# A change to a kernel

A Trainium2 kernel in raw Bass. Each change is traced through the code before it is run; then its result is given, and at the end why.

## The inputs

From the reference program:

~~~python
D_MODEL = 2048
BATCH = 1
SEQ = 256
DEPTH = 1
N_MIXERS = 2
N_A = (DEPTH + N_MIXERS - 1) // N_MIXERS
N_B = DEPTH // N_MIXERS
HEAD_DIM = 64
N_MAPS = D_MODEL // HEAD_DIM
DA_HEADS = N_MAPS // 2
DA_VDIM = 2 * HEAD_DIM
SW_Q_HEADS = N_MAPS
SW_KV_HEADS = 4
SW_WINDOW = 128
BLOCK = 128
NUM_BUCKETS = 32
MAX_DISTANCE = 128
D_FF = 5632
CONV_WIDTH = 3
EPS = 1e-6
kernel_name = "hybrid_diffattn_swa_sink_convffn"
_drawn_inputs = setup_inputs
def setup_inputs(seed: int = 0) -> dict:
    key = jax.random.key(seed)
    ks = jax.random.split(key, 23)
    def nrm(k, shape, scale):
        return jax.random.normal(k, shape, jnp.float32) * scale
    da_w = 2 * DA_HEADS * 2 * HEAD_DIM + DA_HEADS * DA_VDIM
    sw_w = (SW_Q_HEADS + 2 * SW_KV_HEADS) * HEAD_DIM
    return {
        "x": nrm(ks[0], (BATCH, SEQ, D_MODEL), 1.0),
        "rel_table": nrm(ks[1], (NUM_BUCKETS, N_MAPS), 0.5),
        "attn_norm_g": 1.0 + nrm(ks[2], (DEPTH, D_MODEL), 0.02),
        "ffn_norm_g": 1.0 + nrm(ks[3], (DEPTH, D_MODEL), 0.02),
        "da_w_qkv": nrm(ks[4], (N_A, D_MODEL, da_w), D_MODEL ** -0.5),
        "da_w_o": nrm(ks[5], (N_A, DA_HEADS * DA_VDIM, D_MODEL), (DA_HEADS * DA_VDIM) ** -0.5),
        "da_q_gain": 1.0 + nrm(ks[6], (N_A, HEAD_DIM), 0.02),
        "da_k_gain": 1.0 + nrm(ks[7], (N_A, HEAD_DIM), 0.02),
        "da_lam_q1": nrm(ks[8], (N_A, HEAD_DIM), 0.1),
        "da_lam_k1": nrm(ks[9], (N_A, HEAD_DIM), 0.1),
        "da_lam_q2": nrm(ks[10], (N_A, HEAD_DIM), 0.1),
        "da_lam_k2": nrm(ks[11], (N_A, HEAD_DIM), 0.1),
        "da_sub_gain": 1.0 + nrm(ks[12], (N_A, DA_VDIM), 0.02),
        "sw_w_qkv": nrm(ks[13], (N_B, D_MODEL, sw_w), D_MODEL ** -0.5),
        "sw_w_o": nrm(ks[14], (N_B, SW_Q_HEADS * HEAD_DIM, D_MODEL), (SW_Q_HEADS * HEAD_DIM) ** -0.5),
        "sw_q_gain": 1.0 + nrm(ks[15], (N_B, HEAD_DIM), 0.02),
        "sw_k_gain": 1.0 + nrm(ks[16], (N_B, HEAD_DIM), 0.02),
        "sw_sinks": nrm(ks[17], (N_B, SW_Q_HEADS), 1.0),
        "ffn_w_in": nrm(ks[18], (DEPTH, D_MODEL, 2 * D_FF), D_MODEL ** -0.5),
        "ffn_conv_w": nrm(ks[19], (DEPTH, CONV_WIDTH, 2 * D_FF), CONV_WIDTH ** -0.5),
        "ffn_conv_b": nrm(ks[20], (DEPTH, 2 * D_FF), 0.02),
        "ffn_w_out": nrm(ks[21], (DEPTH, D_FF, D_MODEL), D_FF ** -0.5),
    }
def setup_inputs(seed=0):
    import zlib
    import numpy as np
    out = dict(_drawn_inputs(seed))
    spreads = {}
    factors = {'ffn_norm_g': 4.816,
     'da_q_gain': 3.904,
     'da_k_gain': 4.201,
     'da_lam_k1': 8.0,
     'da_lam_q2': 8.0,
     'da_sub_gain': 4.448,
     'ffn_conv_b': 4.697}
    for name, (base, spread) in spreads.items():
        noise = np.random.default_rng([zlib.crc32(name.encode()), seed]).standard_normal(out[name].shape)
        drawn = base * np.exp(spread * noise) if base else spread * noise
        out[name] = __import__('jax').numpy.asarray(drawn.astype(out[name].dtype))
    for name, factor in factors.items():
        out[name] = (out[name] * factor).astype(out[name].dtype)
    return out
~~~

## The kernel

This version passes the check below. Parts that the changes do not touch are left out, as marked.

~~~python
from contextlib import ExitStack
import concourse.bass as bass
from concourse import mybir
F32 = mybir.dt.float32
F32R = mybir.dt.float32r
ALU = mybir.AluOpType
ACT = mybir.ActivationFunctionType
AX_X = mybir.AxisListType.X
P = 128
HEAD_DIM = 64
EPS = 1e-6
MASKED = -1e30
LAM_INIT = 0.2
BANK = 512
RAW_SLOTS = 8
SPLIT_SLOTS = 4
SUB = 1024
PE_PARTS = ("turn_qk", "score", "turn_probs", "values", "turn_o")
ACT_PARTS = ("store_qk", "store_qkT", "exps", "store_probsT", "square_o", "store_oT")
DVE_PARTS = ("store_v", "sum_qk", "norm_qk", "bias", "combine", "norm_o")
QKV_PLAN = dict(turn_qk=(4, 5), score=(5, 6), turn_probs=(9, 10), values=(10, 11), turn_o=(12, 13),
                store_qk=(2,), store_qkT=(7, 8), exps=(9, 10), store_probsT=(12, 13), square_o=(13, 14),
                store_oT=(15, 15),
                store_v=(2,), sum_qk=(3,), norm_qk=(5,), bias=(8, 9), combine=(10, 11), norm_o=(13, 14))
O_PLAN = dict(turn_qk=(3, 4), score=(4, 5), turn_probs=(7, 8), values=(8, 9), turn_o=(9, 11),
# ... lines 26 to 28 left out
def run_plan(plan, parts, step, functions):
    for j in range(2):
        for part in parts:
            if j < len(plan[part]) and plan[part][j] == step:
                functions[part](j)
def build_layer(nc, x, rel_table, bucket_onehot, attn_norm_g, ffn_norm_g, w_qkv, w_o, q_gain, k_gain,
                lam_q1, lam_k1, lam_q2, lam_k2, sub_gain, w_in, conv_w, conv_b, w_out, out):
    S, D = x.shape[1], x.shape[2]
    NB = S // P
    KC = D // P
    MAPS = D // HEAD_DIM
    HEADS = MAPS // 2
    VD = 2 * HEAD_DIM
    FF = w_out.shape[1]
    FC = FF // P
    BUCKETS = rel_table.shape[0]
    TAPS = conv_w.shape[1]
    assert (S, D, VD, TAPS) == (2 * P, 2048, P, 3)
    QKV_GROUPS = HEADS // 2
    QW = 2 * VD
    FFN_BLOCKS = 4
    FFN_GROUPS = FC // FFN_BLOCKS
    HALF = D // 2
    O_BASE = QKV_GROUPS * KC
    IN_BASE = O_BASE + 2 * HEADS
    OUT_BASE = IN_BASE + FFN_GROUPS * KC
    assert not (O_BASE % RAW_SLOTS or IN_BASE % RAW_SLOTS or OUT_BASE % RAW_SLOTS or KC % RAW_SLOTS)
    PIECES = KC // 4
    GROUP_RSTD = NB * 8
    TABLE_W = S + P
    BIAS_COPIES = 32
    CONV_STEP = 10
    with ExitStack() as ctx:
        def sb(name, shape, dt=F32):
            return ctx.enter_context(nc.sbuf_tensor(name, shape, dt))
        def sem(name):
            return ctx.enter_context(nc.semaphore(name))
        resid = sb("resid", [P, NB, D])
        act_hi = sb("act_hi", [P, KC, S], F32R)
        act_lo = sb("act_lo", [P, KC, S], F32R)
        weight_raw = sb("weight_raw", [P, RAW_SLOTS, SUB])
# ... lines 70 to 73 left out
        shared = sb("shared", [P, FC * S + D])
        pos_bias = shared[:, 0:MAPS * S].rearrange("p (m k) -> p m k", k=S)
        attn_out = shared[:, MAPS * S:MAPS * S + HEADS * S].rearrange("p (h t) -> p h t", t=S)
        hidden = shared[:, 0:FC * S].rearrange("p (c t) -> p c t", t=S)
        scaled = shared[:, FC * S:FC * S + D]
# ... lines 79 to 87 left out
        o_junk = work[:, 4864:5120]
        gain_all = work[:, 2048:2048 + D]
        norm_junk = work[:, 4096:5120]
        conv_rows = work[0:2 * FC, 0:(TAPS + 1) * P].rearrange("c (t p) -> c t p", p=P)
        onehot_sb = work[0:BUCKETS, 512:512 + S]
        bias_rows = work[0:MAPS, 768:768 + TABLE_W]
        pre_gate = work[:, 0:FFN_BLOCKS * S].rearrange("p (i t) -> p i t", t=S)
        pre_up = work[:, FFN_BLOCKS * S:2 * FFN_BLOCKS * S].rearrange("p (i t) -> p i t", t=S)
        head_out = sb("head_out", [P, 2, NB, VD])
        ident = sb("ident", [P, P])
        ones_row = sb("ones_row", [1, P])
        table_sb = sb("table_sb", [BUCKETS, MAPS])
        conv_cols = sb("conv_cols", [P, TAPS + 1, 2 * FC])
        gains = sb("gains", [P, 5])
        lam_vecs = sb("lam_vecs", [P, 4, HEAD_DIM])
        lam_prod = sb("lam_prod", [P, 2, HEAD_DIM])
        lam_dot = sb("lam_dot", [P, 2])
        lam_exp = sb("lam_exp", [P, 2])
        lam_diff = sb("lam_diff", [P, 1])
        neg_lam = sb("neg_lam", [P, 1])
        norm_sq = sb("norm_sq", [P, NB, 4])
# ... lines 109 to 122 left out
        psum = ctx.enter_context(nc.psum_tensor("psum", [P, 8, BANK], F32))
        ps_qkT = psum[:, 4, :]
        ps_o = psum[:, 4, 0:S].rearrange("p (b e) -> p b e", b=NB)
        ps_s1 = psum[:, 5:7, 0:S]
        ps_s0 = psum[:, 5:7, S:S + P]
        ps_pT = psum[:, 7, 0:3 * P].rearrange("p (c q) -> p c q", c=3)
        ps_oT = psum[:, 7, 0:S]
        bias_scratch = nc.dram_tensor("bias_scratch", [MAPS, TABLE_W], F32, kind="Internal").ap()
        bias_copies = nc.dram_tensor("bias_copies", [BIAS_COPIES, MAPS, TABLE_W], F32, kind="Internal").ap()
# ... lines 132 to 134 left out
        weights_used = sem("weights_used")
        chunk_hi_ready = sem("chunk_hi_ready")
        chunk_lo_ready = sem("chunk_lo_ready")
        x_landed = [sem(f"x_landed{i}") for i in range(2 * NB)]
        gain_landed = [sem("attn_gain_landed"), sem("ffn_gain_landed")]
        small_landed = sem("small_landed")
        conv_landed = sem("conv_landed")
        table_landed = sem("table_landed")
        ones_ready = sem("ones_ready")
        gain_spread = sem("gain_spread")
        gain_stored = sem("gain_stored")
        ident_zero = sem("ident_zero")
        ident_ready = sem("ident_ready")
        power_ready = sem("power_ready")
        mask_ready = sem("mask_ready")
        table_summed = sem("table_summed")
        table_stored = sem("table_stored")
        bias_written = sem("bias_written")
        bias_copied = sem("bias_copied")
        bias_landed = sem("bias_landed")
# ... lines 155 to 165 left out
        norm_hi_ready = sem("norm_hi_ready")
        norm_lo_ready = sem("norm_lo_ready")
        qk_summed = sem("qk_summed")
        qk_stored = sem("qk_stored")
# ... lines 170 to 209 left out
        def on_all(vector, n):
            return bass.AP(tensor=vector.tensor, offset=vector.offset, ap=[[0, P], [1, n]])
        def projection_banks(first):
            return [(first + 2 * b + c, b, c) for b in range(NB) for c in range(2)]
        O_FIRST_BANK = (0, 4)
        OUT_FIRST_BANK = (4, 0)
        def piece(q):
            i, b = divmod(q, NB)
            slot = q % 4
            return slice(4 * i, 4 * i + 4), slice(b * P, (b + 1) * P), 4 + slot, slice(slot * BANK, (slot + 1) * BANK)
        def store_half(eng, half):
            for i, (_, b, c) in enumerate(projection_banks(0)):
                eng.wait_ge(resid_added, (2 + half) * 2 * NB + i + 1)
                cols = slice(half * HALF + c * BANK, half * HALF + (c + 1) * BANK)
                eng.dma_start(result_rows[b][:, cols], resid[:, b, cols]).then_inc(out_landed[half], 16)
        block = ctx.enter_context(nc.Block())
        @block.sync
        def _(sp):
            def load(n, slot, dst_cols, src, first=False):
                if not first:
                    sp.wait_ge(lo_ready, n - RAW_SLOTS + 1)
                dst = weight_raw[:, slot, 0:dst_cols]
                if len(src.shape) == 3:
                    dst = dst.rearrange("p (s c) -> p s c", s=src.shape[1])
                sp.dma_start(dst, src).then_inc(raw_landed[slot], 16)
            def load_qkv(g, k, first=False):
                load(g * KC + k, k % RAW_SLOTS, 3 * QW, qkv_rows[k][:, :, bass.ds(g * QW, QW)], first)
            for b in range(NB):
                for i in range(2):
                    cols = slice(i * HALF, (i + 1) * HALF)
                    sp.dma_start(resid[:, b, cols], x_rows[b][:, cols]).then_inc(x_landed[NB * b + i], 16)
            for k in range(RAW_SLOTS):
                load_qkv(0, k, first=True)
            for t in range(TAPS):
                sp.dma_start(conv_rows[:, t, :], conv_w[0, t].rearrange("(c p) -> c p", p=P)).then_inc(conv_landed, 16)
            sp.dma_start(conv_rows[:, TAPS, :], conv_b[0].rearrange("(c p) -> c p", p=P)).then_inc(conv_landed, 16)
            for k in range(RAW_SLOTS, KC):
                load_qkv(0, k)
            with sp.Fori(1, QKV_GROUPS) as g:
                for k in range(KC):
                    load_qkv(g, k)
            for half in range(2):
                with sp.Fori(0, HEADS // RAW_SLOTS) as i:
                    for j in range(RAW_SLOTS):
                        load(O_BASE + half * HEADS + i * RAW_SLOTS + j, j, SUB,
                             o_rows[bass.ds(i * RAW_SLOTS + j, 1), half, :, :].squeeze(0))
                if half == 1:
                    sp.wait_ge(oT_stored, HEADS)
                    sp.dma_start(gain_all, on_all(ffn_norm_g, D)).then_inc(gain_landed[1], 16)
            with sp.Fori(0, FFN_GROUPS) as g:
                for k in range(KC):
                    load(IN_BASE + g * KC + k, k % RAW_SLOTS, SUB, in_rows[k][:, :, bass.ds(g * BANK, BANK)])
            with sp.Fori(0, FC // RAW_SLOTS) as i:
                for j in range(RAW_SLOTS):
                    load(OUT_BASE + i * RAW_SLOTS + j, j, SUB,
                         out_rows[bass.ds(i * RAW_SLOTS + j, 1), 0, :, :].squeeze(0))
            rest = FC % RAW_SLOTS
            for j in range(rest):
                load(OUT_BASE + FC - rest + j, j, SUB, out_rows[FC - rest + j, 0])
            for j in range(rest):
                load(OUT_BASE + FC + j, rest + j, SUB, out_rows[j, 1])
            with sp.Fori(0, FC // RAW_SLOTS) as i:
                for j in range(RAW_SLOTS):
                    load(OUT_BASE + FC + rest + i * RAW_SLOTS + j, j, SUB,
                         out_rows[bass.ds(i * RAW_SLOTS + j + rest, 1), 1, :, :].squeeze(0))
            store_half(sp, 1)
            for half in range(2):
                sp.wait_ge(out_landed[half], 2 * NB * 16)
        @block.gpsimd
        def _(pool):
            pool.memset(ones_row[:, :], 1.0).then_inc(ones_ready, 1)
            pool.memset(ident[:, :], 0.0).then_inc(ident_zero, 1)
            pool.memset(power[:, :], -0.5).then_inc(power_ready, 1)
            pool.memset(eps[:, :], EPS).then_inc(power_ready, 1)
            pool.memset(bias_rows[:, S:TABLE_W], MASKED).then_inc(mask_ready, 1)
            pool.wait_ge(ident_zero, 1)
            pool.affine_select(out=ident[:, :], in_=ident[:, :], compare_op=ALU.not_equal, fill=1.0, base=0,
                               pattern=[[-1, P]], channel_multiplier=1).then_inc(ident_ready, 1)
            pool.wait_ge(table_stored, 1)
            pool.wait_ge(mask_ready, 1)
            pool.dma_start(bias_scratch, bias_rows).then_inc(bias_written, 16)
            pool.wait_ge(bias_written, 16)
            pool.wait_ge(power_ready, 2)
            def norm_rstd_step(which, b):
                n = which * NB + b + 1
                pool.wait_ge(norm_summed, n)
                pool.tensor_tensor(norm_ms[:, b:b + 1], norm_sum[:, b:b + 1], eps[:, b:b + 1],
                                   ALU.add).then_inc(norm_ms_ready, 1)
                pool.wait_ge(norm_ms_ready, n)
                pool.tensor_tensor(norm_rstd[:, b:b + 1], norm_ms[:, b:b + 1], power[:, b:b + 1],
                                   ALU.pow).then_inc(norm_rstd_ready, 1)
            def attention_rstds(g):
                pool.wait_ge(qk_ss_ready, g + 1)
                pool.tensor_tensor(qk_ms[:, :], qk_ss[:, :], eps[:, :], ALU.add).then_inc(qk_ms_ready, 1)
                pool.wait_ge(qk_ms_ready, g + 1)
                pool.tensor_tensor(qk_rstd[:, :], qk_ms[:, :], power[:, :], ALU.pow).then_inc(qk_rstd_ready, 1)
                for j in range(2):
                    pool.wait_ge(o_squared, 2 * g + j + 1)
                    pool.tensor_tensor(o_ms[:, j, :], o_ss[:, j, :], eps[:, 0:NB],
                                       ALU.add).then_inc(o_ms_ready, 1)
                    pool.wait_ge(o_ms_ready, 2 * g + j + 1)
                    pool.tensor_tensor(o_rstd[:, j, :], o_ms[:, j, :], power[:, 0:NB],
                                       ALU.pow).then_inc(o_rstd_ready, 1)
            for b in range(NB):
                norm_rstd_step(0, b)
            pool.dma_start(bias_copies, bass.AP(tensor=bias_scratch.tensor, offset=0,
                                                ap=[[0, BIAS_COPIES], [TABLE_W, MAPS],
                                                    [1, TABLE_W]])).then_inc(bias_copied, 16)
            pool.wait_ge(bias_copied, 16)
            for first in range(0, P, BIAS_COPIES):
                pool.dma_start(pos_bias[first:first + BIAS_COPIES, :, :],
                               bass.AP(tensor=bias_copies.tensor, offset=P - 1 - first,
                                       ap=[[MAPS * TABLE_W - 1, BIAS_COPIES], [TABLE_W, MAPS],
                                           [1, S]])).then_inc(bias_landed, 16)
            for m in range(2):
                rows = slice(m * HEAD_DIM, (m + 1) * HEAD_DIM)
                pool.dma_start(gains[rows, 0:1], q_gain[0].rearrange("(d a) -> d a", a=1)).then_inc(small_landed, 16)
                pool.dma_start(gains[rows, 1:2], k_gain[0].rearrange("(d a) -> d a", a=1)).then_inc(small_landed, 16)
            pool.dma_start(gains[:, 3:4], sub_gain[0].rearrange("(d a) -> d a", a=1)).then_inc(small_landed, 16)
            for i, vec in enumerate((lam_q1, lam_k1, lam_q2, lam_k2)):
                pool.dma_start(lam_vecs[:, i, :], on_all(vec, HEAD_DIM)).then_inc(small_landed, 16)
            with pool.Fori(0, QKV_GROUPS) as g:
                attention_rstds(g)
            for b in range(NB):
                norm_rstd_step(1, b)
            store_half(pool, 0)
        @block.scalar
        def _(act):
            act.dma_start(table_sb[:, :], rel_table).then_inc(table_landed, 16)
            act.dma_start(onehot_sb, bucket_onehot).then_inc(table_landed, 16)
            act.dma_start(gain_all[0:1, :], attn_norm_g).then_inc(gain_landed[0], 16)
            def split_weights(n, slot, cols):
                act.wait_ge(raw_landed[slot % RAW_SLOTS], (n - slot % RAW_SLOTS) * (16 // RAW_SLOTS) + 16)
                if not (isinstance(n, int) and n < SPLIT_SLOTS):
                    act.wait_ge(weights_used, n - SPLIT_SLOTS + 1)
                act.activation(weight_hi[:, slot % SPLIT_SLOTS, 0:cols], weight_raw[:, slot % RAW_SLOTS, 0:cols],
                               ACT.Copy).then_inc(hi_ready, 1)
            def split_chunk(slot, src):
                act.activation(chunk_hi[:, slot % SPLIT_SLOTS, :], src, ACT.Copy).then_inc(chunk_hi_ready, 1)
            def norm_squares(n, b, piece, cols):
                if n:
                    act.wait_ge(norm_squared, n)
                act.activation(norm_junk[:, 0:cols.stop - cols.start], resid[:, b, cols], ACT.Square, scale=D ** -0.5,
                               accum_out=norm_sq[:, b, piece:piece + 1]).then_inc(norm_squared, 1)
            def norm_hi(which, q):
                chunks, tokens, bank, _ = piece(q)
                act.wait_ge(norm_turned, which * NB * PIECES + q + 1)
                act.activation(act_hi[:, chunks, tokens], psum[:, bank, :].rearrange("p (c t) -> p c t", t=P),
                               ACT.Copy).then_inc(norm_hi_ready, 1)
            def attention(g, step, plan):
                def store_qk(_):
                    for b in range(NB):
                        act.wait_ge(qk_summed, NB * g + b + 1)
                        act.activation(qk[:, b, :], psum[:, b, :], ACT.Copy).then_inc(qk_stored, 1)
                    act.wait_ge(qk_stored, NB * g + NB)
                    act.activation(qk_sq, qk.rearrange("p b c -> p (b c)"), ACT.Square,
                                   scale=HEAD_DIM ** -0.5).then_inc(qk_squared, 1)
                def store_qkT(j):
                    act.wait_ge(qk_turned, 2 * g + j + 1)
                    act.activation(qT[:, j, :], ps_qkT[:, 0:S], ACT.Copy, scale=gains[:, 2:3])
                    act.activation(kT[:, j, :], ps_qkT[:, S:2 * S], ACT.Copy).then_inc(qkT_stored, 1)
                def exps(j):
                    act.wait_ge(neg_max_ready, 2 * g + j + 1)
                    for m in range(2):
                        act.activation(scores1[:, j, m, :], scores1[:, j, m, :], ACT.Exp,
                                       bias=neg_max[:, j, 2 + m:3 + m], accum_out=exp_sum[:, j, 2 + m:3 + m])
                    for m in range(2):
                        ins = act.activation(scores0[:, j, m, :], scores0[:, j, m, :], ACT.Exp,
                                             bias=neg_max[:, j, m:m + 1], accum_out=exp_sum[:, j, m:m + 1])
                    ins.then_inc(exps_done, 1)
                def store_probsT(j):
                    act.wait_ge(probs_turned, 2 * g + j + 1)
                    act.activation(probsT[:, j, :, :], ps_pT, ACT.Copy).then_inc(probsT_stored, 1)
                def square_o(j):
                    act.wait_ge(values_summed, 2 * g + j + 1)
                    for b in range(NB):
                        ins = act.activation(o_junk[:, b * VD:(b + 1) * VD], ps_o[:, b, :], ACT.Square, scale=VD ** -0.5,
                                             accum_out=o_ss[:, j, b:b + 1])
                    ins.then_inc(o_squared, 1)
                def store_oT(j):
                    act.wait_ge(o_turned, 2 * g + j + 1)
                    act.activation(attn_out[:, bass.ds(2 * g + j, 1), :].squeeze(1), ps_oT, ACT.Copy,
                                   scale=gains[:, 4:5]).then_inc(oT_stored, 1)
# ... lines 393 to 395 left out
            def convolve(g, bank, first_bank):
# ... lines 397 to 400 left out
                for u in range(2):
                    i = 2 * bank + u
                    col = (FC if i >= FFN_BLOCKS else 0) + g * FFN_BLOCKS + i % FFN_BLOCKS
                    dst = (pre_gate if i < FFN_BLOCKS else pre_up)[:, i % FFN_BLOCKS, :]
                    ins = act.activation(dst, psum[:, first_bank + bank, u * S:(u + 1) * S], ACT.Identity,
                                         bias=conv_cols[:, TAPS, bass.ds(col, 1)],
                                         scale=conv_cols[:, TAPS - 1, bass.ds(col, 1)])
                ins.then_inc(conv_tap2, 1)
            def hidden_step(g, step, first_bank):
                if 2 <= step < 6:
                    convolve(g, step - 2, first_bank)
                if step == 6:
                    act.wait_ge(conv_done, 4 * g + 2)
                    act.activation(pre_gate, pre_gate, ACT.Silu).then_inc(gate_ready, 1)
# ... lines 415 to 418 left out
            norm_hi(0, 0)
            split_weights(0, 0, 3 * QW)
            split_weights(1, 1, 3 * QW)
            norm_hi(0, 1)
            split_weights(2, 2, 3 * QW)
            norm_hi(0, 2)
            norm_hi(0, 3)
            split_weights(3, 3, 3 * QW)
            for k in (4, 5):
                norm_hi(0, 2 * k - 4)
                norm_hi(0, 2 * k - 3)
                split_weights(k, k, 3 * QW)
            for k in range(6, KC):
                split_weights(k, k, 3 * QW)
                if k == CONV_STEP + 3:
                    act.wait_ge(conv_turned, 1)
                    act.activation(conv_cols[:, :, :],
                                   psum[:, 3, 0:(TAPS + 1) * 2 * FC].rearrange("p (t c) -> p t c", c=2 * FC),
                                   ACT.Copy).then_inc(conv_stored, 1)
            act.wait_ge(lam_step, 2)
            act.activation(lam_exp[:, :], lam_dot[:, :], ACT.Exp).then_inc(lam_exped, 1)
            act.wait_ge(bias_landed, P // BIAS_COPIES * 16)
            with act.Fori(1, QKV_GROUPS) as g:
                for k in range(KC):
                    split_weights(g * KC + k, k, 3 * QW)
                    attention(g - 1, k, QKV_PLAN)
            for h in range(HEADS):
# ... lines 446 to 450 left out
            for h in range(HEADS):
                split_weights(O_BASE + HEADS + h, h, SUB)
                split_chunk(h, attn_out[:, h, :])
                if 4 <= h < 4 + 2 * NB:
                    i = h - 4
                    act.wait_ge(resid_added, i + 1)
                    norm_squares(4 + i, i // 2, i % 2, slice((i % 2) * BANK, (i % 2 + 1) * BANK))
            for n in range(3):
                split_weights(IN_BASE + n, n, SUB)
            for i in range(2 * NB):
                act.wait_ge(resid_added, 2 * NB + i + 1)
                norm_squares(8 + i, i // 2, 2 + i % 2, slice(HALF + (i % 2) * BANK, HALF + (i % 2 + 1) * BANK))
            for q in range(0, NB * PIECES, 2):
                norm_hi(1, q)
# ... lines 465 to 495 left out
        def _(dve):
            def split_weights(n, slot, cols):
                dve.wait_ge(hi_ready, n + 1)
                dve.tensor_tensor(weight_lo[:, slot % SPLIT_SLOTS, 0:cols], weight_raw[:, slot % RAW_SLOTS, 0:cols],
                                  weight_hi[:, slot % SPLIT_SLOTS, 0:cols].bitcast(F32),
                                  ALU.subtract).then_inc(lo_ready, 1)
            def split_chunk(m, slot, src):
                dve.wait_ge(chunk_hi_ready, m + 1)
                dve.tensor_tensor(chunk_lo[:, slot % SPLIT_SLOTS, :], src,
                                  chunk_hi[:, slot % SPLIT_SLOTS, :].bitcast(F32),
                                  ALU.subtract).then_inc(chunk_lo_ready, 1)
            def norm_total(which, b, pieces):
                dve.wait_ge(norm_squared, 2 * NB + 2 * NB + 2 * (b + 1) if which else 2 * (b + 1))
                dve.tensor_reduce(norm_sum[:, b:b + 1], norm_sq[:, b, 0:pieces], AX_X, ALU.add).then_inc(norm_summed, 1)
            def norm_scale(which, q):
                (i, b), n = divmod(q, NB), which * NB * PIECES + q
                dve.wait_ge(norm_rstd_ready, which * NB + b + 1)
                if q >= 4:
                    dve.wait_ge(norm_turned, n - 3)
                cols = slice(i * BANK, (i + 1) * BANK)
                dve.scalar_tensor_tensor(out=scaled[:, piece(q)[3]], in0=resid[:, b, cols],
                                         scalar=norm_rstd[:, b:b + 1], in1=gain_all[:, cols],
                                         op0=ALU.mult, op1=ALU.mult).then_inc(norm_scaled, 1)
            def norm_lo(which, q):
                chunks, tokens, bank, _ = piece(q)
                dve.wait_ge(norm_hi_ready, which * NB * PIECES + q + 1)
                dve.tensor_tensor(act_lo[:, chunks, tokens], psum[:, bank, :].rearrange("p (c t) -> p c t", t=P),
                                  act_hi[:, chunks, tokens].bitcast(F32), ALU.subtract).then_inc(norm_lo_ready, 1)
            def normalise(which, base, ahead, cols):
                n = ahead
# ... lines 526 to 540 left out
            def attention(g, step, plan):
                def store_v(_):
                    dve.wait_ge(weights_used, (g + 1) * KC)
                    dve.tensor_copy(v_sb, psum[:, NB, :].rearrange("p (b c) -> p b c", b=NB)).then_inc(v_stored, 1)
                def sum_qk(_):
                    dve.wait_ge(qk_squared, g + 1)
                    dve.tensor_reduce(qk_ss[:, :], qk_sq.rearrange("p (m d) -> p m d", d=HEAD_DIM), AX_X,
                                      ALU.add).then_inc(qk_ss_ready, 1)
                def norm_qk(_):
                    dve.wait_ge(qk_rstd_ready, g + 1)
                    rows = qk.rearrange("p b (m d) -> p (b m) d", d=HEAD_DIM)
                    dve.tensor_tensor(rows, rows, qk_rstd[:, :].unsqueeze(2).to_broadcast([P, GROUP_RSTD, HEAD_DIM]),
                                      ALU.mult).then_inc(qk_normed, 1)
                def bias(j):
                    n = 2 * g + j + 1
                    dve.wait_ge(scores_done, n)
                    maps = bass.ds(4 * g + 2 * j, 2)
                    dve.tensor_tensor(scores1[:, j, :, :], ps_s1, pos_bias[:, maps, :], ALU.add)
                    dve.tensor_tensor(scores0[:, j, :, :], ps_s0, pos_bias[:, maps, P:S],
                                      ALU.add).then_inc(scores_biased, 1)
                    dve.wait_ge(scores_biased, n)
                    dve.tensor_reduce(neg_max[:, j, 2:4], scores1[:, j, :, :], AX_X, ALU.max, negate=True)
                    dve.tensor_reduce(neg_max[:, j, 0:2], scores0[:, j, :, :], AX_X, ALU.max,
                                      negate=True).then_inc(neg_max_ready, 1)
                def combine(j):
                    n = 2 * g + j + 1
# ... lines 567 to 582 left out
                def norm_o(j):
                    dve.wait_ge(o_rstd_ready, 2 * g + j + 1)
                    dve.tensor_tensor(head_out[:, j, :, :], ps_o,
                                      o_rstd[:, j, :].unsqueeze(2).to_broadcast([P, NB, VD]),
                                      ALU.mult).then_inc(o_normed, 1)
                run_plan(plan, DVE_PARTS, step, dict(store_v=store_v, sum_qk=sum_qk, norm_qk=norm_qk, bias=bias,
                                                     combine=combine, norm_o=norm_o))
            def convolve(g, bank, first_bank):
                n = 4 * g + bank + 1
                dve.wait_ge(conv_tap2, n)
                for tap in range(TAPS - 2, -1, -1):
                    shift = TAPS - 1 - tap
                    for u in range(2):
# ... lines 596 to 598 left out
                        ins = dve.scalar_tensor_tensor(
                            out=dst, in0=psum[:, first_bank + bank, u * S:(u + 1) * S - shift],
                            scalar=conv_cols[:, tap, bass.ds(col, 1)], in1=dst, op0=ALU.mult, op1=ALU.add)
                    ins.then_inc(conv_done if tap == 0 else conv_tap1, 1)
                    if tap:
                        dve.wait_ge(conv_tap1, n)
            def hidden_step(g, step, first_bank, steps):
                if step in steps[0:4]:
                    convolve(g, steps.index(step), first_bank)
                if step == steps[4]:
                    dve.wait_ge(gate_ready, g + 1)
                    dve.wait_ge(conv_done, 4 * g + 4)
                    dve.tensor_tensor(hidden[:, bass.ds(g * FFN_BLOCKS, FFN_BLOCKS), :], pre_gate, pre_up,
                                      ALU.mult).then_inc(hidden_ready, 1)
            def add_residual(half, i, first_bank, stage, used):
                bank, b, c = projection_banks(first_bank)[i]
                cols = slice(half * HALF + c * BANK, half * HALF + (c + 1) * BANK)
                if i < 2 * NB - 1:
                    dve.wait_ge(proj_summed, (2 * stage + half) * (2 * NB - 1) + i + 1)
                else:
                    dve.wait_ge(weights_used, used)
                dve.tensor_tensor(resid[:, b, cols], psum[:, bank, :], resid[:, b, cols],
                                  ALU.add).then_inc(resid_added, 1)
            dve.wait_ge(table_summed, 1)
            dve.tensor_copy(bias_rows[:, 0:S], psum[0:MAPS, 3, 0:S]).then_inc(table_stored, 1)
            for q in range(4):
                dve.wait_ge(gain_spread, q + 1)
                dve.tensor_copy(gain_all[:, q * BANK:(q + 1) * BANK], psum[:, 4 + q, :]).then_inc(gain_stored, 1)
            norm_total(0, 0, 2)
            dve.wait_ge(gain_stored, 4)
            norm_scale(0, 0)
            norm_total(0, 1, 2)
            norm_lo(0, 0)
            split_weights(0, 0, 3 * QW)
            norm_scale(0, 1)
            split_weights(1, 1, 3 * QW)
            norm_scale(0, 2)
            norm_lo(0, 1)
            norm_scale(0, 3)
            split_weights(2, 2, 3 * QW)
            norm_lo(0, 2)
            norm_lo(0, 3)
            split_weights(3, 3, 3 * QW)
            for k in (4, 5):
                for q in (2 * k - 4, 2 * k - 3):
                    norm_scale(0, q)
                for q in (2 * k - 4, 2 * k - 3):
                    norm_lo(0, q)
                split_weights(k, k, 3 * QW)
            for k in range(6, KC):
                split_weights(k, k, 3 * QW)
            dve.wait_ge(small_landed, 9 * 16)
            dve.tensor_tensor(gains[:, 2:3], gains[:, 0:1], gains[:, 1:2], ALU.mult).then_inc(gains_step, 1)
            dve.tensor_scalar(gains[:, 4:5], gains[:, 3:4], 1.0 - LAM_INIT, None, ALU.mult).then_inc(gains_step, 1)
            lam_pairs = lam_vecs[:, :, :].rearrange("p (i s) d -> p i s d", s=2)
            dve.tensor_tensor(lam_prod[:, :, :], lam_pairs[:, :, 0, :], lam_pairs[:, :, 1, :],
                              ALU.mult).then_inc(lam_step, 1)
            dve.wait_ge(gains_step, 2)
# ... lines 657 to 665 left out
            with dve.Fori(1, QKV_GROUPS) as g:
                for k in range(KC):
                    split_weights(g * KC + k, k, 3 * QW)
                    attention(g - 1, k, QKV_PLAN)
            for h in range(HEADS):
# ... lines 671 to 682 left out
            for b in range(NB):
                norm_total(1, b, 4)
            dve.wait_ge(gain_landed[1], 16)
            done = normalise(1, IN_BASE, 3, SUB)
            for k in range(done, KC):
# ... lines 688 to 719 left out
        def _(pe):
            def product(dst, left, right, start, stop):
                (left_hi, left_lo), (right_hi, right_lo) = left, right
                pe.matmul(dst, left_hi, right_hi, start=start, stop=False, skip_group_check=True)
                pe.matmul(dst, left_hi, right_lo, start=False, stop=False, skip_group_check=True)
                return pe.matmul(dst, left_lo, right_hi, start=False, stop=stop, skip_group_check=True)
            def act_part(k, tokens):
                return act_hi[:, k, tokens], act_lo[:, k, tokens]
            def weight_part(slot, cols):
                return weight_hi[:, slot % SPLIT_SLOTS, cols], weight_lo[:, slot % SPLIT_SLOTS, cols]
            def queries_keys(k, b):
                return product(psum[:, b, :], act_part(k, slice(b * P, (b + 1) * P)),
                               weight_part(k, slice(0, 2 * QW)), k == 0, k == KC - 1)
            def value_rows(k, b):
                return product(psum[:, NB, b * QW:(b + 1) * QW], act_part(k, slice(b * P, (b + 1) * P)),
                               weight_part(k, slice(2 * QW, 3 * QW)), k == 0 and b == 0, k == KC - 1)
            def qkv(g, k, first=False):
                pe.wait_ge(lo_ready, g * KC + k + 1)
                for b in range(NB):
                    if k == 0 and not first:
                        pe.wait_ge(qk_stored, NB * (g - 1) + b + 1)
                    mm = queries_keys(k, b)
                    if k == KC - 1:
                        mm.then_inc(qk_summed, 1)
                if k == 0 and not first:
                    pe.wait_ge(v_stored, g)
                for b in range(NB):
                    mm = value_rows(k, b)
                mm.then_inc(weights_used, 1)
            def norm_turn(which, q):
                _, _, bank, cols = piece(q)
                n = which * NB * PIECES + q
                pe.wait_ge(norm_scaled, n + 1)
                if q >= 4:
                    pe.wait_ge(norm_lo_ready, n - 3)
                for c in range(4):
                    mm = turn(psum[:, bank, c * P:(c + 1) * P], scaled[:, cols][:, c * P:(c + 1) * P])
                mm.then_inc(norm_turned, 1)
            def norm_step(which, k):
                if k == 0:
                    for q in range(4):
                        norm_turn(which, q)
                if k in (2, 3):
                    for q in (2 * k, 2 * k + 1):
                        norm_turn(which, q)
                if k % 4 == 0:
                    pe.wait_ge(norm_lo_ready, (which * PIECES + k // 4 + 1) * NB)
            def turn(dst, src, k=P):
                return pe.transpose(dst, src, ident[0:k, 0:k])
            def attention(g, step, plan):
                def turn_qk(j):
                    pe.wait_ge(qk_normed, g + 1)
                    if j == 1:
                        pe.wait_ge(qkT_stored, 2 * g + 1)
                    for part in range(2):
                        for b in range(NB):
                            cols = slice(part * QW + j * VD, part * QW + (j + 1) * VD)
                            mm = turn(ps_qkT[:, part * S + b * P:part * S + (b + 1) * P], qk[:, b, cols])
                    mm.then_inc(qk_turned, 1)
                def score(j):
                    pe.wait_ge(qkT_stored, 2 * g + j + 1)
                    if j == 1:
                        pe.wait_ge(scores_biased, 2 * g + 1)
                    for m in range(2):
                        rows = slice(m * HEAD_DIM, (m + 1) * HEAD_DIM)
                        pe.matmul(ps_s1[:, m, :], qT[rows, j, P:S], kT[rows, j, :], start=True, stop=True)
                    for m in range(2):
                        rows = slice(m * HEAD_DIM, (m + 1) * HEAD_DIM)
                        mm = pe.matmul(ps_s0[:, m, :], qT[rows, j, 0:P], kT[rows, j, 0:P], start=True, stop=True)
                    mm.then_inc(scores_done, 1)
                def turn_probs(j):
                    pe.wait_ge(probs_ready, 2 * g + j + 1)
                    if j == 1:
                        pe.wait_ge(probsT_stored, 2 * g + 1)
                    for c in range(NB):
                        turn(ps_pT[:, c, :], scores1[:, j, 0, c * P:(c + 1) * P])
                    turn(ps_pT[:, NB, :], scores0[:, j, 0, :]).then_inc(probs_turned, 1)
                def values(j):
                    pe.wait_ge(probsT_stored, 2 * g + j + 1)
                    if j == 0:
                        pe.wait_ge(qkT_stored, 2 * g + 2)
                    else:
                        pe.wait_ge(o_normed, 2 * g + 1)
                    cols = slice(j * VD, (j + 1) * VD)
                    pe.matmul(ps_o[:, 0, :], probsT[:, j, NB, :], v_sb[:, 0, cols], start=True, stop=True)
                    pe.matmul(ps_o[:, 1, :], probsT[:, j, 0, :], v_sb[:, 0, cols], start=True, stop=False)
                    pe.matmul(ps_o[:, 1, :], probsT[:, j, 1, :], v_sb[:, 1, cols], start=False,
                              stop=True).then_inc(values_summed, 1)
                def turn_o(j):
                    pe.wait_ge(o_normed, 2 * g + j + 1)
                    if j == 0:
                        pe.wait_ge(probsT_stored, 2 * g + 2)
                    else:
                        pe.wait_ge(oT_stored, 2 * g + 1)
                    turn(ps_oT[:, 0:P], head_out[:, j, 0, :])
                    turn(ps_oT[:, P:S], head_out[:, j, 1, :]).then_inc(o_turned, 1)
                run_plan(plan, PE_PARTS, step, dict(turn_qk=turn_qk, score=score, turn_probs=turn_probs,
                                                    values=values, turn_o=turn_o))
            def project(n, m, slot, banks, start=False, stop=False, free=None):
                pe.wait_ge(lo_ready, n + 1)
                pe.wait_ge(chunk_lo_ready, m + 1)
                for i, (bank, b, c) in enumerate(banks):
# ... lines 822 to 824 left out
                    s = slot % SPLIT_SLOTS
                    mm = product(psum[:, bank, :], (chunk_hi[:, s, tokens], chunk_lo[:, s, tokens]),
                                 weight_part(slot, slice(c * BANK, (c + 1) * BANK)), start, stop)
                    if stop and i < 2 * NB - 1:
                        mm.then_inc(proj_summed, 1)
                mm.then_inc(weights_used, 1)
            def ffn_in(g, k, first_bank):
                pe.wait_ge(lo_ready, IN_BASE + g * KC + k + 1)
                for i in range(2 * FFN_BLOCKS):
                    mm = product(psum[:, first_bank + i // 2, (i % 2) * S:(i % 2 + 1) * S],
                                 weight_part(k, slice(i * P, (i + 1) * P)), act_part(k, slice(0, S)),
                                 k == 0 and i % 2 == 0, k == KC - 1)
                    if k == KC - 1 and i % 2 and i < 2 * FFN_BLOCKS - 1:
                        mm.then_inc(ffn_summed, 1)
                mm.then_inc(weights_used, 1)
            pe.wait_ge(ones_ready, 1)
            pe.wait_ge(gain_landed[0], 16)
            for q in range(4):
                pe.matmul(psum[:, 4 + q, :], ones_row[:, :], gain_all[0:1, q * BANK:(q + 1) * BANK], start=True,
                          stop=True).then_inc(gain_spread, 1)
            pe.wait_ge(table_landed, 32)
            pe.matmul(psum[0:MAPS, 3, 0:S], table_sb[:, :], onehot_sb, start=True,
                      stop=True).then_inc(table_summed, 1)
            pe.wait_ge(ident_ready, 1)
            for b in range(NB):
                norm_turn(0, b)
                pe.wait_ge(norm_lo_ready, b + 1)
                for k in range(2):
                    pe.wait_ge(lo_ready, k + 1)
                    queries_keys(k, b)
                    mm = value_rows(k, b)
                    if b == NB - 1:
                        mm.then_inc(weights_used, 1)
            norm_turn(0, 2)
            norm_turn(0, 3)
            for k in range(2, KC):
                norm_step(0, k)
                qkv(0, k, first=True)
                if k == CONV_STEP:
                    pe.wait_ge(conv_landed, (TAPS + 1) * 16)
                    pe.wait_ge(table_stored, 1)
                    for t in range(TAPS + 1):
                        mm = turn(psum[:, 3, t * 2 * FC:(t + 1) * 2 * FC], conv_rows[:, t, :], 2 * FC)
                    mm.then_inc(conv_turned, 1)
            with pe.Fori(1, QKV_GROUPS) as g:
                for k in range(KC):
                    qkv(g, k)
                    attention(g - 1, k, QKV_PLAN)
            def o_half(half, step):
                n = half * HEADS + step
                def free(i):
                    if half == 1:
                        pe.wait_ge(oT_stored, HEADS)
                    elif i < NB:
                        pe.wait_ge(qk_stored, NB * QKV_GROUPS - NB + i + 1)
                    elif i == NB:
                        pe.wait_ge(v_stored, QKV_GROUPS)
                project(O_BASE + n, n, step, projection_banks(O_FIRST_BANK[half]), step == 0,
                        step == HEADS - 1, free)
# ... lines 884 to 888 left out
            for k in range(KC):
                norm_step(1, k)
                ffn_in(0, k, 0)
            with pe.Fori(0, FFN_GROUPS // 2) as pair:
# ... lines 893 to 896 left out
            def out_chunk(half, c, slot, start=False, stop=False):
                def free(i):
                    pe.wait_ge(conv_done, 4 * (FFN_GROUPS - 1 + half))
                project(OUT_BASE + half * FC + c, 2 * HEADS + half * FC + c, slot,
                        projection_banks(OUT_FIRST_BANK[half]), start, stop, free)
# ... lines 902 to 916 left out
INPUTS = ["x", "rel_table", "attn_norm_g", "ffn_norm_g", "da_w_qkv", "da_w_o", "da_q_gain", "da_k_gain",
          "da_lam_q1", "da_lam_k1", "da_lam_q2", "da_lam_k2", "da_sub_gain", "ffn_w_in", "ffn_conv_w",
          "ffn_conv_b", "ffn_w_out"]
def bucket_rows(seq, buckets, max_distance=128):
    import numpy as np
    exact = buckets // 2
    d = np.arange(seq - 1, -1, -1)
    ratio = np.log(np.maximum(d, 1).astype(np.float32) / np.float32(exact)) / np.float32(np.log(max_distance / exact))
    large = np.minimum(exact + (ratio * np.float32(buckets - exact)).astype(np.int32), buckets - 1)
    bucket = np.where(d < exact, d, large)
    return (bucket[None, :] == np.arange(buckets)[:, None]).astype(np.float32)
def kernel(**inputs):
# ... lines 929 to 935 left out
    aps = {name: nc.dram_tensor("in_" + name, a.shape, mybir.dt.from_np(a.dtype), kind="ExternalInput").ap()
           for name, a in arrays.items()}
    out = nc.dram_tensor("result", inputs["x"].shape, mybir.dt.float32, kind="ExternalOutput").ap()
# ... lines 939 to 945 left out
~~~

## The check

Each version is built for the chip and then run in the instruction-level simulator with its race detector on. The run must end, and the outputs must be finite and agree with the reference within bounds. A version can fail by a data race, a semaphore race, a deadlock, NaN or inf, wrong values, a read of memory that it has not written, or a refusal by the build. The simulator fills memory that was never written with NaN and refuses most reads of bytes that still belong to an earlier tile. The race detector takes semaphore waits and drains, with what follows from them, as order. Queue order serves between TensorE's matmuls and transposes, except in the row-tile case below; on another engine it does not order a compute instruction's write after an earlier compute instruction's read, whatever the distance. It also counts as data races, when nothing orders them, two engines on one PSUM bank and 32-partition quadrant, reads included; two matmuls from different row tiles of one tiling mode into one bank and quadrant; and two Pool instructions in which different Q7 cores both read or both write the same 16 partitions, the cores being counted from each operand's start partition. A wait on an engine's compute instruction covers its earlier compute instructions. Most reads of SBUF or PSUM bytes last written under another tensor's name are refused, padding included.

## Change 1, to the kernel above

~~~diff
--- before.py
+++ after.py
@@ -57,7 +57,7 @@
     GROUP_RSTD = NB * 8
     TABLE_W = S + P
     BIAS_COPIES = 32
-    CONV_STEP = 10
+    TABLE_STEP, CONV_STEP = 4, 10
     with ExitStack() as ctx:
         def sb(name, shape, dt=F32):
             return ctx.enter_context(nc.sbuf_tensor(name, shape, dt))
@@ -96,6 +96,7 @@
         head_out = sb("head_out", [P, 2, NB, VD])
         ident = sb("ident", [P, P])
         ones_row = sb("ones_row", [1, P])
+        warm_up = sb("warm_up", [1, 1])
         table_sb = sb("table_sb", [BUCKETS, MAPS])
         conv_cols = sb("conv_cols", [P, TAPS + 1, 2 * FC])
         gains = sb("gains", [P, 5])
@@ -141,6 +142,7 @@
         conv_landed = sem("conv_landed")
         table_landed = sem("table_landed")
         ones_ready = sem("ones_ready")
+        warmed_up = sem("warmed_up")
         gain_spread = sem("gain_spread")
         gain_stored = sem("gain_stored")
         ident_zero = sem("ident_zero")
@@ -285,10 +287,6 @@
             pool.wait_ge(ident_zero, 1)
             pool.affine_select(out=ident[:, :], in_=ident[:, :], compare_op=ALU.not_equal, fill=1.0, base=0,
                                pattern=[[-1, P]], channel_multiplier=1).then_inc(ident_ready, 1)
-            pool.wait_ge(table_stored, 1)
-            pool.wait_ge(mask_ready, 1)
-            pool.dma_start(bias_scratch, bias_rows).then_inc(bias_written, 16)
-            pool.wait_ge(bias_written, 16)
             pool.wait_ge(power_ready, 2)
             def norm_rstd_step(which, b):
                 n = which * NB + b + 1
@@ -312,6 +310,10 @@
                                        ALU.pow).then_inc(o_rstd_ready, 1)
             for b in range(NB):
                 norm_rstd_step(0, b)
+            pool.wait_ge(table_stored, 1)
+            pool.wait_ge(mask_ready, 1)
+            pool.dma_start(bias_scratch, bias_rows).then_inc(bias_written, 16)
+            pool.wait_ge(bias_written, 16)
             pool.dma_start(bias_copies, bass.AP(tensor=bias_scratch.tensor, offset=0,
                                                 ap=[[0, BIAS_COPIES], [TABLE_W, MAPS],
                                                     [1, TABLE_W]])).then_inc(bias_copied, 16)
@@ -335,9 +337,11 @@
             store_half(pool, 0)
         @block.scalar
         def _(act):
+            act.dma_start(gain_all[0:1, :], attn_norm_g).then_inc(gain_landed[0], 16)
             act.dma_start(table_sb[:, :], rel_table).then_inc(table_landed, 16)
             act.dma_start(onehot_sb, bucket_onehot).then_inc(table_landed, 16)
-            act.dma_start(gain_all[0:1, :], attn_norm_g).then_inc(gain_landed[0], 16)
+            act.wait_ge(ones_ready, 1)
+            act.activation(warm_up[:, :], ones_row[:, 0:1], ACT.Square).then_inc(warmed_up, 1)
             def split_weights(n, slot, cols):
                 act.wait_ge(raw_landed[slot % RAW_SLOTS], (n - slot % RAW_SLOTS) * (16 // RAW_SLOTS) + 16)
                 if not (isinstance(n, int) and n < SPLIT_SLOTS):
@@ -425,9 +429,9 @@
             norm_hi(0, 3)
             split_weights(3, 3, 3 * QW)
             for k in (4, 5):
+                split_weights(k, k, 3 * QW)
                 norm_hi(0, 2 * k - 4)
                 norm_hi(0, 2 * k - 3)
-                split_weights(k, k, 3 * QW)
             for k in range(6, KC):
                 split_weights(k, k, 3 * QW)
                 if k == CONV_STEP + 3:
@@ -619,32 +623,38 @@
                     dve.wait_ge(weights_used, used)
                 dve.tensor_tensor(resid[:, b, cols], psum[:, bank, :], resid[:, b, cols],
                                   ALU.add).then_inc(resid_added, 1)
-            dve.wait_ge(table_summed, 1)
-            dve.tensor_copy(bias_rows[:, 0:S], psum[0:MAPS, 3, 0:S]).then_inc(table_stored, 1)
-            for q in range(4):
+            def store_gain(q):
                 dve.wait_ge(gain_spread, q + 1)
                 dve.tensor_copy(gain_all[:, q * BANK:(q + 1) * BANK], psum[:, 4 + q, :]).then_inc(gain_stored, 1)
+            def scale_first(q):
+                dve.wait_ge(gain_stored, q // NB + 1)
+                norm_scale(0, q)
+            store_gain(0)
+            store_gain(1)
             norm_total(0, 0, 2)
-            dve.wait_ge(gain_stored, 4)
-            norm_scale(0, 0)
+            scale_first(0)
             norm_total(0, 1, 2)
             norm_lo(0, 0)
             split_weights(0, 0, 3 * QW)
-            norm_scale(0, 1)
+            scale_first(1)
             split_weights(1, 1, 3 * QW)
-            norm_scale(0, 2)
+            store_gain(2)
             norm_lo(0, 1)
-            norm_scale(0, 3)
+            scale_first(2)
+            store_gain(3)
             split_weights(2, 2, 3 * QW)
+            scale_first(3)
             norm_lo(0, 2)
+            split_weights(3, 3, 3 * QW)
             norm_lo(0, 3)
-            split_weights(3, 3, 3 * QW)
             for k in (4, 5):
                 for q in (2 * k - 4, 2 * k - 3):
-                    norm_scale(0, q)
+                    scale_first(q)
+                split_weights(k, k, 3 * QW)
                 for q in (2 * k - 4, 2 * k - 3):
                     norm_lo(0, q)
-                split_weights(k, k, 3 * QW)
+            dve.wait_ge(table_summed, 1)
+            dve.tensor_copy(bias_rows[:, 0:S], psum[0:MAPS, 3, 0:S]).then_inc(table_stored, 1)
             for k in range(6, KC):
                 split_weights(k, k, 3 * QW)
             dve.wait_ge(small_landed, 9 * 16)
@@ -837,17 +847,18 @@
                     if k == KC - 1 and i % 2 and i < 2 * FFN_BLOCKS - 1:
                         mm.then_inc(ffn_summed, 1)
                 mm.then_inc(weights_used, 1)
+            def spread_gain(q):
+                pe.matmul(psum[:, 4 + q, :], ones_row[:, :], gain_all[0:1, q * BANK:(q + 1) * BANK], start=True,
+                          stop=True).then_inc(gain_spread, 1)
             pe.wait_ge(ones_ready, 1)
             pe.wait_ge(gain_landed[0], 16)
-            for q in range(4):
-                pe.matmul(psum[:, 4 + q, :], ones_row[:, :], gain_all[0:1, q * BANK:(q + 1) * BANK], start=True,
-                          stop=True).then_inc(gain_spread, 1)
-            pe.wait_ge(table_landed, 32)
-            pe.matmul(psum[0:MAPS, 3, 0:S], table_sb[:, :], onehot_sb, start=True,
-                      stop=True).then_inc(table_summed, 1)
+            for q in range(3):
+                spread_gain(q)
             pe.wait_ge(ident_ready, 1)
             for b in range(NB):
                 norm_turn(0, b)
+                if b == 0:
+                    spread_gain(3)
                 pe.wait_ge(norm_lo_ready, b + 1)
                 for k in range(2):
                     pe.wait_ge(lo_ready, k + 1)
@@ -858,8 +869,16 @@
             norm_turn(0, 2)
             norm_turn(0, 3)
             for k in range(2, KC):
-                norm_step(0, k)
+                if k in (4, 5):
+                    norm_turn(0, 2 * k - 4)
+                    norm_turn(0, 2 * k - 3)
+                if k % 4 == 0:
+                    pe.wait_ge(norm_lo_ready, (k // 4 + 1) * NB)
                 qkv(0, k, first=True)
+                if k == TABLE_STEP:
+                    pe.wait_ge(table_landed, 32)
+                    pe.matmul(psum[0:MAPS, 3, 0:S], table_sb[:, :], onehot_sb, start=True,
+                              stop=True).then_inc(table_summed, 1)
                 if k == CONV_STEP:
                     pe.wait_ge(conv_landed, (TAPS + 1) * 16)
                     pe.wait_ge(table_stored, 1)
~~~

### Trace

1. Inventory, in diff order.
 - `TABLE_STEP = 4` is new.
 - New tile `warm_up` [1,1] and new semaphore `warmed_up`.
 - Pool: the `table_stored` and `mask_ready` waits and the `bias_scratch` store with its wait move below the two `norm_rstd_step(0, b)` calls.
 - ACT: the gain row load is issued first; a `Square` from `ones_row` to `warm_up` is added.
 - ACT k=4,5: `split_weights` now precedes the two `norm_hi`.
 - DVE: the table copy (bank 3 to `bias_rows`) moves after k=5; gain copies interleave with scales; `scale_first` waits `gain_stored` at `q // NB + 1`; splits and `norm_lo` are reordered.
 - PE: `spread_gain(3)` follows `norm_turn(0, 0)`; turns q=4..7 move from k=2,3 to k=4,5; the table matmul into bank 3 moves after `qkv(0, 4)`.

2. `warm_up`. The source is `ones_row[:, 0:1]`, written by Pool's memset with `ones_ready`; ACT has `act.wait_ge(ones_ready, 1)`. PE only reads the same row. Nobody reads `warm_up` or waits on `warmed_up`, and SBUF to SBUF on one partition is legal for ScalarE. Space: a few bytes. The total cannot be formed, since lines 70 to 73 and 109 to 122 are left out.

3. Pool move. Could `norm_rstd_step` have needed anything from the removed block? It waits `norm_summed` and its own `norm_ms_ready`; `eps` and `power` come under `power_ready` 2, whose wait stays. The store still follows both `table_stored` and `mask_ready`, and `bias_copies` still follows `bias_written`. Nothing lost its wait.

4. Later reads of `bias_rows` by the DMA: can a reuse of `work` overtake them now that they happen later? The first reusers are in the group loop. ACT passes `act.wait_ge(bias_landed, ...)` = 64 before the loop. DVE's `store_v` at step 2 comes after `split_weights(16, ...)`, which waits `hi_ready` 17, an increment behind ACT's wait. Bias landing follows copying, which follows the scratch write, so the read of `bias_rows` is finished. Whatever the unseen views are, that chain covers them. Meanwhile `conv_rows` holds columns 0:512, `onehot_sb` 512:768, `bias_rows` 768:1152, `gain_all` 2048:4096 and `norm_junk` 4096:5120: all disjoint.

5. Gain coverage. `scale_first(q)` uses columns of i = q//2. q=0,1 need gain 0 and wait 1; q=2,3 wait 2; q=4,5 wait 3; q=6,7 wait 4. `gain_stored` is incremented only by DVE's copies in order 0,1,2,3, so each value has one meaning, and the wait closes the same-engine read after write.

6. Row 0 of `gain_all`: DVE overwrites the row that PE is still to read. `store_gain(q)` waits `gain_spread` q+1. While `spread_gain(3)` is pending, DVE can write only columns 0:1536; matmul 3 reads 1536:2048. Disjoint, and `store_gain(3)` waits 4.

7. Banks 4..7. Is a gain copy from bank 4+q finished before `norm_turn(0, q)` writes it? Turn q waits `norm_scaled` q+1. DVE order is store 0, store 1, scale 0, scale 1, store 2, scale 2, store 3, scale 3. Each store(q) precedes scale(q), and a wait on an engine's compute instruction covers its earlier compute instructions. Bank 7: spread 3, store 3, scale 3, turn 3. This also orders the K=1 matmul against the full-row transpose, so no row-tile question remains. ACT reads of bank 4 start only after `norm_turned` 1, when DVE is past the copy of bank 4; `norm_lo` waits `norm_hi_ready`.

8. Start-up run for deadlock.
 - PE: spreads 0..2, then turn 0 waits scaled 1. DVE reaches scale 0 through stores 0 and 1, total 0 and Pool's first rstd. Pool is not blocked on the table.
 - DVE: total 1, lo 0 (ACT hi 0 after turn 0), split 0, scale 1 (rstd 2), split 1 (ACT splits 0 and 1 precede hi 1).
 - PE: after turn 0, spread 3, lo 1, `lo_ready` 1 and 2, then turn 1 with scaled 2.
 - DVE: store 2 (spread 3 reached), lo 1 (hi 1 from turn 1), scale 2, store 3 (spread 4), split 2 (ACT split 2), scale 3, lo 2.
 - PE: b=1 needs lo 2, then turns 2 and 3 with scaled 3 and 4. ACT hi 2, hi 3, split 3. DVE split 3, lo 3.
 No cycle.

9. k=2..5.
 - PE k=2,3 needs `lo_ready` 3 and 4 and chunks 2,3, part of pieces 0 and 1, whose `norm_lo_ready` 2 was already awaited.
 - DVE at k=4: scale 4 and 5 wait `norm_turned` 1 and 2; split 4 needs `hi_ready` 5. ACT split 4 needs `weights_used` 1, given in the b=1 pass.
 - PE k=4: turn 4 waits scaled 5 and `norm_lo_ready` 1, turn 5 waits 6 and 2; then `norm_lo_ready` 4; `qkv` needs `lo_ready` 5, given by DVE's split 4, which now precedes lo 4.
 - ACT hi 4, 5 follow those turns, DVE lo 4, 5 follow them, then scale 6, 7.
 - ACT split 5 waits `weights_used` 2. PE turns 6, 7 wait scaled 7, 8 and `norm_lo_ready` 3, 4; `qkv(0, 5)` waits `lo_ready` 6, given by split 5 before lo 6.
 ACT hi 6, 7 follow split 5. Closed.

10. Was a wait lost by dropping `norm_step(0, k)`? Its k%4 wait was `(k // 4 + 1) * NB`: 4 at k=4, 6 at k=8, 8 at k=12. The new line gives the same. Chunks 8..11 are q=4,5 (count 6) and 12..15 are q=6,7 (count 8). Bank reuse by q=4..7 keeps its wait inside `norm_turn`. `norm_step(1, k)` is untouched.

11. Table. The matmul after `qkv(0, 4)` writes bank 3, partitions 0:32; projection sums use banks 0, 1, 2, so its start clears no open group's bits. Operands are covered by `table_landed` 32. DVE copies after k=5 with `table_summed` 1; PE reaches that after k=4, which needs only split 4 and lo 3. PE's next write to bank 3 at k=10 waits `table_stored` 1, and DVE's copy comes before split 6, so it is reachable and also orders the different row sizes.

12. ACT load order: each load has its own semaphore count, 16 for the gain and 32 for both table loads together; swapping them changes no threshold. DVE later waits `small_landed` 144, from Pool's DMAs after the table chain, which needs only the earlier DVE copy. No cycle.

13. Weighing. No fault appears. The riskiest new access is the gain copy from bank 7, interleaved with normalisation turns in the same banks; `pe.wait_ge(norm_scaled, n + 1)` with store 3 before scale 3 closes it. What remains is the unseen setup lines and space. The forecast is a pass.

Verdict before the run: it passes the check (chance of passing: 92 in 100).

### Result

The version passed the check.

## Why change 1 passed

A near version deadlocked:

~~~text
DeadlockException: Deadlock detected!
simulate(): machine quiescent with 29 timeline(s) still parked — deadlock:
  core 0 I-2114: parked on SemWait { wait: SyncWait { sync_type: semaphore, id: 143, ant_name: Some("norm_rstd_ready"), wait_mode: sem_ge_imm, wait_value: Some(1), wait_reg: None }, receive_overhead_ns: 7 }
  core 0 I-3415: parked on SemWait { wait: SyncWait { sync_type: semaphore, id: 144, ant_name: Some("norm_scaled"), wait_mode: sem_ge_imm, wait_value: Some(1), wait_reg: None }, receive_overhead_ns: 29 }
[cut]
~~~

From that version to this one:

~~~diff
--- before.py
+++ after.py
@@ -288,8 +288,4 @@
             pool.affine_select(out=ident[:, :], in_=ident[:, :], compare_op=ALU.not_equal, fill=1.0, base=0,
                                pattern=[[-1, P]], channel_multiplier=1).then_inc(ident_ready, 1)
-            pool.wait_ge(table_stored, 1)
-            pool.wait_ge(mask_ready, 1)
-            pool.dma_start(bias_scratch, bias_rows).then_inc(bias_written, 16)
-            pool.wait_ge(bias_written, 16)
             pool.wait_ge(power_ready, 2)
             def norm_rstd_step(which, b):
@@ -315,4 +311,8 @@
             for b in range(NB):
                 norm_rstd_step(0, b)
+            pool.wait_ge(table_stored, 1)
+            pool.wait_ge(mask_ready, 1)
+            pool.dma_start(bias_scratch, bias_rows).then_inc(bias_written, 16)
+            pool.wait_ge(bias_written, 16)
             pool.dma_start(bias_copies, bass.AP(tensor=bias_scratch.tensor, offset=0,
                                                 ap=[[0, BIAS_COPIES], [TABLE_W, MAPS],
~~~

The risky place is Pool's early queue. The table copy on DVE now stands after the `for k in (4, 5)` loop, and its matmul on PE after `qkv(0, 4, first=True)`. Pool's `pool.wait_ge(table_stored, 1)` must therefore come after the first reciprocal roots. In this version `for b in range(NB): norm_rstd_step(0, b)` stands before it. To give `norm_rstd_ready`, Pool now waits only for `norm_summed` from DVE and for `ident_zero`, `power_ready` and `norm_ms_ready` from its own instructions, so `scale_first(0)` and then `norm_turn(0, 0)` can run.

The near version kept the wait above the roots. Pool then waits for `table_stored`. DVE reaches that copy only past `scale_first(0)`, where `norm_scale` waits for `norm_rstd_ready` 1, which is the park of I-2114. PE waits for `norm_scaled` 1 in `norm_turn(0, 0)`, the park of I-3415, so the table matmul is never reached. The Pool park is not in the printed part of the message; it is read from the code.

Before the change the old order was safe because PE issued the table matmul, and DVE the `table_stored` copy, ahead of any normalisation. The deciding rule comes from the code: each queue runs in its own order, and a wait at its head blocks everything behind it.

On a chip. No chip run of this version is shown, and a pass in the simulator leaves that open.

The trace in hindsight. Step 8 decided it with "Pool is not blocked on the table"; step 3 checked the move but did not say that the old place would close a cycle. Step 11, "which needs only split 4 and lo 3", is false: before `qkv(0, 4)` PE also issues `norm_turn(0, 4)` and `norm_turn(0, 5)`, which wait `norm_scaled` 5 and 6. DVE gives both before the table copy, so no cycle follows. Step 12, "which needs only the earlier DVE copy", is false: Pool's chain also waits `mask_ready` 1 and its own DMA counts, and follows both roots. The other counts hold. Step 2 left the space total open and step 4 leaned on unseen views of `work`; the pass settles both for the build and simulator.

To carry over. When a producer step is moved later on its engines, find every queue that waits for it and check that nothing the producer itself needs stands behind that wait; here the table wait on Pool had to move below the roots.
